# A change to a kernel

A Trainium2 kernel in Tile. Each change is traced through the code before it is run; then its result is given, and at the end why.

## The inputs

From the reference program:

~~~python
D_MODEL = 2048
BATCH = 1
SEQ = 512
DEPTH = 1
CHUNK = 64
QUERY_BLOCK = 128
D_MIX = D_MODEL
SB_WIDTH = D_MIX // 2
SB_HEADS = 8
SB_HEAD_DIM = SB_WIDTH // SB_HEADS
GLA_VALUE_WIDTH = D_MIX - SB_WIDTH
GLA_HEADS = 4
GLA_KEY_WIDTH = GLA_VALUE_WIDTH // 2
GLA_HEAD_K = GLA_KEY_WIDTH // GLA_HEADS
GLA_HEAD_V = GLA_VALUE_WIDTH // GLA_HEADS
GLA_GATE_RANK = 16
GLA_GATE_TAU = 16.0
NORM_EPS = 1e-6
SPLIT_SIZES = (SB_WIDTH, SB_WIDTH, SB_WIDTH, SB_WIDTH,
               GLA_KEY_WIDTH, GLA_KEY_WIDTH, GLA_VALUE_WIDTH,
               GLA_VALUE_WIDTH, GLA_GATE_RANK)
IN_WIDTH = sum(SPLIT_SIZES)
kernel_name = "hybrid_stickbreaking_gla_block"
_drawn_inputs = setup_inputs
def setup_inputs(seed: int = 0) -> dict:
    key = jax.random.key(seed)
    ks = jax.random.split(key, 11)
    f32 = jnp.float32
    x = jax.random.normal(ks[0], (BATCH, SEQ, D_MODEL), f32)
    norm_gain = 1.0 + 0.02 * jax.random.normal(ks[1], (DEPTH, D_MODEL), f32)
    w_in = jax.random.normal(ks[2], (DEPTH, D_MODEL, IN_WIDTH), f32) * D_MODEL ** -0.5
    sb_q_gain = 1.0 + 0.02 * jax.random.normal(ks[3], (DEPTH, SB_HEAD_DIM), f32)
    sb_k_gain = 1.0 + 0.02 * jax.random.normal(ks[4], (DEPTH, SB_HEAD_DIM), f32)
    sb_o_gain = 1.0 + 0.02 * jax.random.normal(ks[5], (DEPTH, SB_WIDTH), f32)
    gla_w_alpha = jax.random.normal(ks[6], (DEPTH, GLA_GATE_RANK, GLA_KEY_WIDTH), f32) * GLA_GATE_RANK ** -0.5
    gla_b_alpha = 0.1 * jax.random.normal(ks[7], (DEPTH, GLA_KEY_WIDTH), f32)
    gla_o_gain = 1.0 + 0.02 * jax.random.normal(ks[8], (DEPTH, GLA_VALUE_WIDTH), f32)
    w_out = jax.random.normal(ks[9], (DEPTH, D_MIX, D_MODEL), f32) * (0.5 * D_MIX ** -0.5)
    return {"x": x, "norm_gain": norm_gain, "w_in": w_in, "sb_q_gain": sb_q_gain,
            "sb_k_gain": sb_k_gain, "sb_o_gain": sb_o_gain, "gla_w_alpha": gla_w_alpha,
            "gla_b_alpha": gla_b_alpha, "gla_o_gain": gla_o_gain, "w_out": w_out}
def setup_inputs(seed=0):
    import zlib
    import numpy as np
    out = dict(_drawn_inputs(seed))
    spreads = {}
    factors = {'norm_gain': 5.157,
     'sb_q_gain': 8.0,
     'sb_k_gain': 8.0,
     'sb_o_gain': 8.0,
     'gla_b_alpha': 6.373,
     'gla_o_gain': 8.0}
    for name, (base, spread) in spreads.items():
        noise = np.random.default_rng([zlib.crc32(name.encode()), seed]).standard_normal(out[name].shape)
        drawn = base * np.exp(spread * noise) if base else spread * noise
        out[name] = __import__('jax').numpy.asarray(drawn.astype(out[name].dtype))
    for name, factor in factors.items():
        out[name] = (out[name] * factor).astype(out[name].dtype)
    return out
~~~

## The kernel

This version passes the check below. Lines that stand in the diff are not repeated here, as marked.

~~~python
from contextlib import ExitStack
import concourse.bass as bass
import concourse.tile as tile
from concourse import mybir
from concourse._compat import with_exitstack
F32 = mybir.dt.float32
F32R = mybir.dt.float32r
AF = mybir.ActivationFunctionType
ALU = mybir.AluOpType
PSUM = bass.MemoryType.PSUM
P = 128
S = 512
D = 2048
NK = D // P
NB = S // P
KU = 2
NU = NK // KU
NG_IN = 14
NG_OUT = 4
SBH = 8
GH = 4
RANK = 16
EPS = 1e-6
# ... lines 24 to 119 stand in the diff
                    k = u * KU + i
                    js = slice(j * P, (j + 1) * P)
                    first, last = k == 0, k == NK - 1
                    if tmajor:
                        terms = [(a_hi[k][:, js], hi[:, i, :]), (a_hi[k][:, js], lo[:, i, :]),
                                 (a_lo[k][:, js], hi[:, i, :])]
                    else:
# ... lines 127 to 293 stand in the diff
            nc.gpsimd.affine_select(out=sp[:, ds], in_=sp[:, ds], compare_op=ALU.is_gt, fill=0.0,
                                    base=0, pattern=[[-1, P]], channel_multiplier=1)
        cs = wk(f"cs_{tag}")
        nc.vector.tensor_tensor_scan(cs[:, ::-1], rst[:, ::-1], sp[:, ::-1], 0.0, ALU.mult, ALU.add)
        nc.vector.tensor_tensor(cs, ps, cs, ALU.subtract)
        for d in diag:
            ds = slice(d * P, (d + 1) * P)
# ... lines 301 to 396 stand in the diff
    t = w.reshape(NK, P, n, S)
    if order is not None:
        t = t[order]
    t = t.reshape(NU, KU, P, n, S).transpose(3, 0, 2, 1, 4)
    return np.ascontiguousarray(t)
def kernel(x, norm_gain, w_in, sb_q_gain, sb_k_gain, sb_o_gain, gla_w_alpha,
           gla_b_alpha, gla_o_gain, w_out):
    import numpy as np
    import concourse.bacc as bacc
    from concourse.bass_utils import run_bass_kernel_spmd
    a = np.asarray
    w = a(w_in)[0]
    rows = [a(norm_gain)[0].reshape(16, P), a(sb_q_gain)[0].reshape(1, P), a(sb_k_gain)[0].reshape(1, P),
# ... lines 410 to 415 stand in the diff
        "vecs": np.ascontiguousarray(np.concatenate(rows, 0).T),
        "w_out": _tiled(a(w_out)[0], list(range(8, 16)) + list(range(8))),
    }
    nc = bacc.Bacc("TRN2", target_bir_lowering=False, num_devices=1)
    args = [nc.dram_tensor(f"in_{k}", v.shape, mybir.dt.from_np(v.dtype), kind="ExternalInput").ap()
            for k, v in arrays.items()]
    o = nc.dram_tensor("out_0", (S, D), F32, kind="ExternalOutput").ap()
    with tile.TileContext(nc) as tc:
        body(tc, *args, o)
    r = run_bass_kernel_spmd(nc, [{f"in_{k}": v for k, v in arrays.items()}], core_ids=[0])
    return r.results[0]["out_0"].reshape(1, S, D)
~~~

## The check

Each version is built for the chip and then run in the instruction-level simulator with its race detector on. The run must end, and the outputs must be finite and agree with the reference within bounds. A version can fail by a data race, a semaphore race, a deadlock, NaN or inf, wrong values, a read of memory that it has not written, or a refusal by the build. The simulator fills memory that was never written with NaN and refuses most reads of bytes that still belong to an earlier tile. Tile gives a tile its slot at its first write; tiles of one tag take their slots in the order in which the code first writes them, while other ready work may be reordered; a deadlock over slots is found when the kernel is built. The race detector takes semaphore waits and drains, with what follows from them, as order. Queue order serves between TensorE's matmuls and transposes, except in the row-tile case below; on another engine it does not order a compute instruction's write after an earlier compute instruction's read, whatever the distance. It also counts as data races, when nothing orders them, two engines on one PSUM bank and 32-partition quadrant, reads included; two matmuls from different row tiles of one tiling mode into one bank and quadrant; and two Pool instructions in which different Q7 cores both read or both write the same 16 partitions, the cores being counted from each operand's start partition. A wait on an engine's compute instruction covers its earlier compute instructions. Most reads of SBUF or PSUM bytes last written under another tensor's name are refused, padding included.

## Change 1, to the kernel above

~~~diff
--- before.py
+++ after.py
@@ -24,96 +24,107 @@
 INV_TAU = 1.0 / 16.0
 HD_SCALE = float(P) ** -0.5
 V_NG, V_GQ, V_GK, V_GO, V_BA, V_GGO, NV = 0, 16, 17, 18, 26, 30, 38
+NWK, NWT, NRING = 8, 6, 26
+URGENT = 1500
+LAT_W = 12.0
+class Sides:
+    def __init__(self):
+        self.t = 0.0
+        self.chains = []
+    def spawn(self, gen):
+        c = [gen, None, self.t]
+        self.chains.append(c)
+        self.advance(c)
+    def advance(self, c):
+        try:
+            y = next(c[0])
+        except StopIteration:
+            self.chains.remove(c)
+            return
+        c[1], c[2] = (y, self.t) if callable(y) else (None, self.t + y)
+    def step(self):
+        for c in self.chains:
+            if c[2] <= self.t and (c[1] is None or c[1]()):
+                self.advance(c)
+                return
+    def until(self, cond):
+        while not cond():
+            t = self.t
+            self.step()
+            if self.t == t:
+                self.t += 0.5
+    def idle(self):
+        return not self.chains
 @with_exitstack
-def body(ctx: ExitStack, tc: tile.TileContext, x, w_in, w_lr, w_alpha, vecs, w_out, out):
+def body(ctx: ExitStack, tc: tile.TileContext, x, xT, w_in, w_lr, w_alpha, vecs, w_out, out):
     nc = tc.nc
-    nc.scalar.preload_act_table_set("natural_log_exp_and_others")
     const = ctx.enter_context(tc.tile_pool(name="const", bufs=1))
     hpool = ctx.enter_context(tc.tile_pool(name="hpool", bufs=1))
     wpool = ctx.enter_context(tc.tile_pool(name="wpool", bufs=1))
     work = ctx.enter_context(tc.tile_pool(name="work", bufs=1))
     small = ctx.enter_context(tc.tile_pool(name="small", bufs=1))
+    ring = ctx.enter_context(tc.tile_pool(name="ring", bufs=1))
     pacc = ctx.enter_context(tc.tile_pool(name="pacc", bufs=4, space=PSUM))
     pside = ctx.enter_context(tc.tile_pool(name="pside", bufs=4, space=PSUM))
+    ctx.enter_context(tc.manual_schedule(engines={mybir.EngineType.PE}))
+    side = Sides()
+    def mm(o, l, r, **kw):
+        n = r.free_size()
+        slow = 4.0 if l.dtype == F32 or n < 256 else 1.0
+        side.t += n * slow * 0.422e-3
+        nc.tensor.matmul(o, l, r, **kw)
+    def transpose(o, i):
+        side.t += 0.109
+        nc.tensor.transpose(o, i, ident)
     def ptile(name):
         return pside.tile([P, S], F32, name=name, tag="side")
-    def wk(name, dt=F32, bufs=None):
-        return work.tile([P, S], dt, name=name, tag="wk", bufs=8)
+    def wk(name, dt=F32):
+        return work.tile([P, S], dt, name=name, tag="wk", bufs=NWK)
+    held = [0]
+    def rt(name, dt=F32):
+        held[0] += 1
+        assert held[0] <= NRING, name
+        return ring.tile([P, S], dt, name=name, tag="ring", bufs=NRING)
+    def drop(n):
+        held[0] -= n
+    def room(n):
+        return lambda: held[0] + n <= NRING
+    def spl(name):
+        return work.tile([P, S], F32R, name=name, tag="spl", bufs=8)
     def sm(name, n):
         return small.tile([P, n], F32, name=name, tag=f"sm{n}", bufs=16)
-    ident = const.tile([P, P], F32, name="ident")
-    nc.gpsimd.memset(ident, 1.0)
-    nc.gpsimd.affine_select(out=ident, in_=ident, compare_op=ALU.is_equal, fill=0.0,
-                            base=0, pattern=[[-1, P]], channel_multiplier=1)
-    ones = const.tile([P, S], F32, name="ones")
-    nc.gpsimd.memset(ones, 1.0)
-    blk = const.tile([P, S], F32, name="blk")
-    nc.gpsimd.memset(blk, 1.0)
-    nc.gpsimd.memset(blk.rearrange("p (b c) -> p b c", b=NB)[:, :, 0:1], 0.0)
-    rstB = const.tile([P, S], F32, name="rstB")
-    nc.gpsimd.memset(rstB, 1.0)
-    nc.gpsimd.memset(rstB[:, 383:384], 0.0)
-    rstC = const.tile([P, S], F32, name="rstC")
-    nc.gpsimd.memset(rstC, 1.0)
-    nc.gpsimd.memset(rstC[:, 255:256], 0.0)
-    h_hi = [hpool.tile([P, S], F32R, name=f"h_hi{k}") for k in range(NK)]
-    h_lo = [hpool.tile([P, S], F32R, name=f"h_lo{k}") for k in range(NK)]
-    def rstd_of(ss, n, d, tag):
-        v = sm(f"v_{tag}", n)
-        nc.vector.tensor_scalar(v, ss, 1.0 / d, EPS, ALU.mult, ALU.add)
-        y = sm(f"y_{tag}", n)
-        nc.scalar.activation(y, v, AF.Ln)
-        nc.scalar.activation(y, y, AF.Exp, scale=-0.5)
-        t = sm(f"t_{tag}", n)
-        nc.vector.tensor_tensor(t, y, y, ALU.mult)
-        nc.vector.scalar_tensor_tensor(t, t, -0.5, v, ALU.mult, ALU.mult)
-        r = sm(f"r_{tag}", n)
-        nc.vector.scalar_tensor_tensor(r, t, 1.5, y, ALU.add, ALU.mult)
-        return r
-    with tc.tile_pool(name="xpool", bufs=1) as xpool:
-        xs = []
-        for j in range(NB):
-            xt = xpool.tile([P, D], F32, name=f"x{j}")
-            nc.sync.dma_start(xt, x[j * P:(j + 1) * P, :])
-            xs.append(xt)
-        vec = const.tile([P, NV], F32, name="vec")
-        nc.scalar.dma_start(vec, vecs)
-        junk = xpool.tile([P, D], F32, name="junk")
-        for j in range(NB):
-            ss = sm(f"ssx{j}", 1)
-            nc.scalar.activation(junk, xs[j], AF.Square, accum_out=ss)
-            r = rstd_of(ss, 1, D, f"x{j}")
-            nc.vector.tensor_scalar(xs[j], xs[j], r, None, ALU.mult)
-        for k in range(NK):
-            ps = ptile(f"xT{k}")
-            for j in range(NB):
-                nc.tensor.transpose(ps[:, j * P:(j + 1) * P], xs[j][:, k * P:(k + 1) * P], ident)
-            g = vec[:, V_NG + k:V_NG + k + 1]
-            nc.scalar.activation(h_hi[k], ps, AF.Copy, scale=g)
-            nc.vector.scalar_tensor_tensor(h_lo[k], ps, g, h_hi[k].bitcast(F32), ALU.mult, ALU.subtract)
-        lr_st = xpool.tile([P, NK, RANK], F32, name="lr_st")
-        nc.scalar.dma_start(lr_st, w_lr)
-        lr_w = xpool.tile([P, NK, P], F32R, name="lr_w")
-        nc.gpsimd.memset(lr_w.bitcast(F32), 0.0)
-        nc.scalar.copy(lr_w[:, :, 0:RANK], lr_st)
-        nc.vector.tensor_tensor(lr_w[:, :, RANK:2 * RANK], lr_st, lr_w[:, :, 0:RANK].bitcast(F32), ALU.subtract)
-        ps = ptile("lr_ps")
-        for k in range(NK):
-            nc.tensor.matmul(ps, lr_w[:, k, :], h_hi[k], start=k == 0, stop=False)
-            nc.tensor.matmul(ps, lr_w[:, k, :], h_lo[k], start=False, stop=k == NK - 1)
-        lrT = wk("lrT")
-        nc.scalar.copy(lrT, ps)
+    def urgent():
+        return tc.high_priority(offset=URGENT)
+    turn = [0]
+    def evac(dst, src, scale=None):
+        turn[0] ^= 1
+        if turn[0]:
+            if scale is None:
+                nc.scalar.copy(dst, src)
+            else:
+                nc.scalar.activation(dst, src, AF.Copy, scale=scale)
+        elif scale is None:
+            nc.vector.tensor_copy(dst, src)
+        else:
+            nc.vector.tensor_scalar(dst, src, scale, None, ALU.mult)
+    def blocked(ap, n=NB):
+        return ap.rearrange("p (b c) -> p b c", b=n)
+    def spread(ap, n, c):
+        return ap.rearrange("p (b o) -> p b o", o=1).broadcast_to([P, n, c])
     def weight_unit(src, tag):
-        st = wpool.tile([P, KU, S], F32, name=f"st_{tag}", tag="st", bufs=3)
-        nc.sync.dma_start(st, src)
-        hi = wpool.tile([P, KU, S], F32R, name=f"hi_{tag}", tag="hi", bufs=3)
-        nc.scalar.copy(hi, st)
-        lo = wpool.tile([P, KU, S], F32R, name=f"lo_{tag}", tag="lo", bufs=3)
-        nc.vector.tensor_tensor(lo, st, hi.bitcast(F32), ALU.subtract)
+        with urgent():
+            st = wpool.tile([P, KU, S], F32, name=f"st_{tag}", tag="st", bufs=2)
+            nc.sync.dma_start(st, src)
+            hi = wpool.tile([P, KU, S], F32R, name=f"hi_{tag}", tag="hi", bufs=3)
+            nc.scalar.copy(hi, st)
+            lo = wpool.tile([P, KU, S], F32R, name=f"lo_{tag}", tag="lo", bufs=3)
+            nc.vector.tensor_tensor(lo, st, hi.bitcast(F32), ALU.subtract)
         return hi, lo
-    def product(src, a_hi, a_lo, tmajor, tag):
+    def product(src, a_hi, a_lo, tmajor, tag, before=None):
         acc = [pacc.tile([P, S], F32, name=f"acc_{tag}_{j}", tag="acc") for j in range(4)]
         for u in range(NU):
+            if before is not None:
+                before(u)
             hi, lo = weight_unit(src[u], f"{tag}_{u}")
             for j in range(4):
                 for i in range(KU):
@@ -127,167 +138,297 @@
                         terms = [(hi[:, i, js], a_hi[k]), (hi[:, i, js], a_lo[k]),
                                  (lo[:, i, js], a_hi[k])]
                     for n, (l, r) in enumerate(terms):
-                        nc.tensor.matmul(acc[j], l, r, start=first and n == 0, stop=last and n == 2)
+                        mm(acc[j], l, r, start=first and n == 0, stop=last and n == 2)
+                if u < NU - 1 or j == 3:
+                    side.step()
         return acc
-    wa = work.tile([P, S], F32, name="wa")
-    nc.gpsimd.memset(wa, 0.0)
-    nc.scalar.dma_start(wa[0:RANK, :], w_alpha)
-    nc.scalar.dma_start(wa[RANK:2 * RANK, :], w_alpha)
-    ring = ctx.enter_context(tc.tile_pool(name="ring", bufs=1))
-    def rt(name, dt=F32):
-        return ring.tile([P, S], dt, name=name, tag="ring", bufs=34)
-    qe, ke, amid = [], [], []
-    for h in range(GH):
-        ps = ptile(f"lg{h}")
-        nc.tensor.matmul(ps, wa[:, h * P:(h + 1) * P], lrT, start=True, stop=True)
-        lg = wk(f"lgs{h}")
-        nc.scalar.activation(lg, ps, AF.Identity, bias=vec[:, V_BA + h:V_BA + h + 1])
-        e = wk(f"lge{h}")
-        nc.scalar.activation(e, lg, AF.Abs)
-        nc.scalar.activation(e, e, AF.Exp, scale=-1.0)
-        nc.scalar.activation(e, e, AF.Ln, bias=1.0)
-        nc.vector.scalar_tensor_tensor(lg, lg, 0.0, e, ALU.min, ALU.subtract)
-        cum = wk(f"cum{h}")
-        nc.vector.tensor_tensor_scan(cum, blk, lg, 0.0, ALU.mult, ALU.add)
-        cum3 = cum.rearrange("p (b c) -> p b c", b=NB)
-        am = sm(f"amid{h}", NB)
-        nc.scalar.activation(am.rearrange("p (b o) -> p b o", o=1), cum3[:, :, 63:64], AF.Exp, scale=INV_TAU)
-        cp = wk(f"cp{h}")
-        cp3 = cp.rearrange("p (b c) -> p b c", b=NB)
-        nc.vector.tensor_tensor(cp3, cum3, cum3[:, :, 63:64].broadcast_to([P, NB, P]), ALU.subtract)
-        qe_h, ke_h = rt(f"qe{h}"), rt(f"ke{h}")
-        nc.scalar.activation(qe_h, cp, AF.Exp, scale=INV_TAU)
-        nc.scalar.activation(ke_h, cp, AF.Exp, scale=-INV_TAU)
-        qe.append(qe_h), ke.append(ke_h), amid.append(am)
+    with urgent():
+        nc.scalar.preload_act_table_set("natural_log_exp_and_others")
+    vec = const.tile([P, NV], F32, name="vec")
+    with urgent():
+        nc.scalar.dma_start(vec, vecs)
+    h_hi = [hpool.tile([P, S], F32R, name=f"h_hi{k}") for k in range(NK)]
+    h_lo = [hpool.tile([P, S], F32R, name=f"h_lo{k}") for k in range(NK)]
+    def load_h(u):
+        with urgent():
+            for k in range(u * KU, (u + 1) * KU):
+                xk = ring.tile([P, S], F32, name=f"xk{k}", tag="ring", bufs=NRING)
+                nc.sync.dma_start(xk, xT[k * P:(k + 1) * P, :])
+                g = vec[:, V_NG + k:V_NG + k + 1]
+                nc.scalar.activation(h_hi[k], xk, AF.Copy, scale=g)
+                nc.vector.scalar_tensor_tensor(h_lo[k], xk, g, h_hi[k].bitcast(F32), ALU.mult, ALU.subtract)
+    ident = const.tile([P, P], F32, name="ident")
+    nc.gpsimd.memset(ident, 1.0)
+    nc.gpsimd.affine_select(out=ident, in_=ident, compare_op=ALU.is_equal, fill=0.0,
+                            base=0, pattern=[[-1, P]], channel_multiplier=1)
+    runs = const.tile([P, 2 * S], F32, name="runs")
+    nc.gpsimd.memset(runs, 1.0)
+    nc.gpsimd.memset(runs[:, S - 1:S], 0.0)
+    whole = runs[:, S:2 * S]
+    rstB = runs[:, P:P + S]
+    rstC = runs[:, 2 * P:2 * P + S]
+    ones = runs[:, S:S + P]
+    def rsqrt(v, n, tag):
+        y = sm(f"y_{tag}", n)
+        nc.scalar.activation(y, v, AF.Ln)
+        nc.scalar.activation(y, y, AF.Exp, scale=-0.5)
+        t = sm(f"t_{tag}", n)
+        nc.vector.tensor_tensor(t, y, y, ALU.mult)
+        nc.vector.scalar_tensor_tensor(t, t, -0.5, v, ALU.mult, ALU.mult)
+        r = sm(f"r_{tag}", n)
+        nc.vector.scalar_tensor_tensor(r, t, 1.5, y, ALU.add, ALU.mult)
+        return r
+    def rstd_of(ss, n, d, tag):
+        v = sm(f"v_{tag}", n)
+        nc.vector.tensor_scalar(v, ss, 1.0 / d, EPS, ALU.mult, ALU.add)
+        return rsqrt(v, n, tag)
+    rstd = const.tile([P, NB], F32, name="rstd")
+    rstd2 = const.tile([P, NB], F32, name="rstd2")
+    rbc = const.tile([P, S], F32, name="rbc")
+    gqs = const.tile([P, 1], F32, name="gqs")
+    gk = vec[:, V_GK:V_GK + 1]
+    def x_norm():
+        ss16 = sm("ssx", 16)
+        for j in range(NB):
+            for i in range(4):
+                xt = wk(f"xt{j}_{i}")
+                with urgent():
+                    nc.sync.dma_start(xt, x[j * P:(j + 1) * P, i * S:(i + 1) * S])
+                    nc.scalar.activation(xt, xt, AF.Square, accum_out=ss16[:, j * 4 + i:j * 4 + i + 1])
+        ss4 = sm("ssx4", NB)
+        nc.vector.tensor_reduce(ss4, blocked(ss16), mybir.AxisListType.X, ALU.add)
+        nc.vector.tensor_copy(rstd, rstd_of(ss4, NB, D, "x"))
+        nc.vector.scalar_tensor_tensor(rstd2, rstd, 1.0 / P, rstd, ALU.mult, ALU.mult)
+        nc.vector.tensor_scalar(gqs, vec[:, V_GQ:V_GQ + 1], HD_SCALE, None, ALU.mult)
+        dgs = []
+        for j in range(NB):
+            dg = work.tile([P, P], F32, name=f"dg{j}", tag="dg", bufs=2)
+            nc.vector.tensor_scalar(dg, ident, rstd[:, j:j + 1], None, ALU.mult)
+            dgs.append(dg)
+            if j % 2:
+                yield 22.0 if j == 1 else 1.0
+                if j == 1:
+                    ps = ptile("rbc_ps")
+                for jj in (j - 1, j):
+                    mm(ps[:, jj * P:(jj + 1) * P], ones, dgs[jj], start=True, stop=True)
+        nc.vector.tensor_copy(rbc, ps)
+        done.add("rbc")
+    done = set()
+    qe, ke, gm = [], [], []
+    def decays():
+        lr_st = wk("lr_st")
+        nc.sync.dma_start(lr_st[:, 0:NK * RANK], w_lr)
+        wa = rt("wa")
+        nc.gpsimd.memset(wa, 0.0)
+        nc.sync.dma_start(wa[0:RANK, :], w_alpha)
+        nc.sync.dma_start(wa[RANK:2 * RANK, :], w_alpha)
+        blk = rt("blk")
+        nc.gpsimd.memset(blk, 1.0)
+        nc.gpsimd.memset(blocked(blk)[:, :, 0:1], 0.0)
+        lws = []
+        for q in range(4):
+            lw = spl(f"lr_w{q}")
+            nc.gpsimd.memset(lw.bitcast(F32), 0.0)
+            lw4 = blocked(lw)
+            src = lr_st[:, q * 4 * RANK:(q + 1) * 4 * RANK].rearrange("p (k r) -> p k r", k=4)
+            nc.scalar.copy(lw4[:, :, 0:RANK], src)
+            nc.vector.tensor_tensor(lw4[:, :, RANK:2 * RANK], src, lw4[:, :, 0:RANK].bitcast(F32), ALU.subtract)
+            lws.append(lw)
+        yield 8.0
+        yield lambda: "rbc" in done
+        ps = ptile("lr_ps")
+        for k in range(NK):
+            w = lws[k // 4][:, (k % 4) * P:(k % 4 + 1) * P]
+            mm(ps, w, h_hi[k], start=k == 0, stop=False)
+            mm(ps, w, h_lo[k], start=False, stop=k == NK - 1)
+            if k % 4 == 3 and k < NK - 1:
+                yield 0.0
+        lrT = wk("lrT")
+        nc.vector.tensor_tensor(lrT, ps, rbc, ALU.mult)
+        yield 2.5
+        for h in range(GH):
+            ps = ptile(f"lg{h}")
+            mm(ps, wa[:, h * P:(h + 1) * P], lrT, start=True, stop=True)
+            lg = wk(f"lgs{h}")
+            nc.scalar.activation(lg, ps, AF.Identity, bias=vec[:, V_BA + h:V_BA + h + 1])
+            e = wk(f"lge{h}")
+            nc.scalar.activation(e, lg, AF.Abs)
+            nc.scalar.activation(e, e, AF.Exp, scale=-1.0)
+            nc.scalar.activation(e, e, AF.Ln, bias=1.0)
+            nc.vector.scalar_tensor_tensor(lg, lg, 0.0, e, ALU.min, ALU.subtract)
+            cum = e
+            nc.vector.tensor_tensor_scan(cum, blk, lg, 0.0, ALU.mult, ALU.add)
+            mid = blocked(cum)[:, :, 63:64]
+            am = sm(f"amid{h}", NB)
+            nc.scalar.activation(am.rearrange("p (b o) -> p b o", o=1), mid, AF.Exp, scale=INV_TAU)
+            cp = lg
+            nc.vector.tensor_tensor(blocked(cp), blocked(cum), mid.broadcast_to([P, NB, P]), ALU.subtract)
+            qe_h, ke_h = rt(f"qe{h}"), rt(f"ke{h}")
+            nc.scalar.activation(qe_h, cp, AF.Exp, scale=INV_TAU)
+            nc.scalar.activation(ke_h, cp, AF.Exp, scale=-INV_TAU)
+            g = sm(f"gm{h}", 3)
+            nc.vector.tensor_tensor(g.rearrange("p (b o) -> p b o", o=1), blocked(qe_h)[:, 0:3, P - 1:P],
+                                    am[:, 1:4].rearrange("p (b o) -> p b o", o=1), ALU.mult)
+            nc.vector.scalar_tensor_tensor(qe_h, qe_h, HD_SCALE, rbc, ALU.mult, ALU.mult)
+            nc.vector.tensor_tensor(ke_h, ke_h, rbc, ALU.mult)
+            qe.append(qe_h), ke.append(ke_h), gm.append(g)
+            if h == GH - 1:
+                drop(2)
+            if h < GH - 1:
+                yield 3.0
+        done.add("decays")
+    def by_token(src, tag, before=None):
+        acc = product(src, h_hi, h_lo, True, tag, before)
+        v = []
+        side.until(room(NB))
+        for j in range(NB):
+            t = rt(f"{tag}_{j}")
+            with urgent():
+                evac(t, acc[j], rstd[:, j:j + 1])
+            v.append(t)
+        return v
+    def decayed(src, f, tag):
+        acc = product(src, h_hi, h_lo, False, tag)
+        r = []
+        side.until(room(1))
+        for h in range(GH):
+            t = rt(f"{tag}d{h}")
+            with urgent():
+                nc.vector.tensor_tensor(t, acc[h], f[h], ALU.mult)
+            drop(1)
+            r.append(t)
+        return r
     onT = [None] * 16
-    acc = product(w_in[8], h_hi, h_lo, False, "gq")
-    qd = []
-    for h in range(GH):
-        t = rt(f"qd{h}")
-        nc.vector.scalar_tensor_tensor(t, acc[h], HD_SCALE, qe[h], ALU.mult, ALU.mult)
-        qd.append(t)
-    acc = product(w_in[9], h_hi, h_lo, False, "gk")
-    ki = []
-    for h in range(GH):
-        t = rt(f"ki{h}")
-        nc.vector.tensor_tensor(t, acc[h], ke[h], ALU.mult)
-        ki.append(t)
-    scT, kin, gm = [], [], []
-    for h in range(GH):
-        ps = ptile(f"sc{h}")
-        for b in range(NB):
-            bs = slice(b * P, (b + 1) * P)
-            nc.tensor.matmul(ps[:, bs], ki[h][:, bs], qd[h][:, bs], start=True, stop=True)
-        t = rt(f"scT{h}")
-        nc.scalar.copy(t, ps)
-        nc.gpsimd.affine_select(out=t.rearrange("p (b c) -> p b c", b=NB), in_=t.rearrange("p (b c) -> p b c", b=NB),
-                                compare_op=ALU.is_ge, fill=0.0, base=0, pattern=[[0, NB], [1, P]], channel_multiplier=-1)
-        scT.append(t)
+    def gla_keys(h, kin):
+        yield 3.0
+        yield room(1)
         ps = ptile(f"kt{h}")
         for b in range(NB - 1):
             bs = slice(b * P, (b + 1) * P)
-            nc.tensor.transpose(ps[:, bs], ki[h][:, bs], ident)
+            transpose(ps[:, bs], ki[h][:, bs])
         t = rt(f"kin{h}")
         nc.vector.tensor_copy(t[:, :3 * P], ps[:, :3 * P])
-        kin.append(t)
-        g = sm(f"gm{h}", 3)
-        last = qe[h].rearrange("p (b c) -> p b c", b=NB)[:, 0:3, P - 1:P]
-        nc.vector.tensor_tensor(g.rearrange("p (b o) -> p b o", o=1), last,
-                                amid[h][:, 1:4].rearrange("p (b o) -> p b o", o=1), ALU.mult)
-        gm.append(g)
-    def gla_head(h, v):
+        kin[h] = t
+    def gla_head(h):
+        v = gv[h // 2]
         vs = slice((h % 2) * 256, (h % 2) * 256 + 256)
-        m = [None]
-        kv0 = ptile(f"kv{h}_0")
-        kv1 = ptile(f"kv{h}_1")
+        yield 3.0
+        yield lambda: h < 2 or onT[8 + 2 * (h - 2)] is not None
+        kv0, kv1 = ptile(f"kv{h}_0"), ptile(f"kv{h}_1")
         kvs = [kv0[:, 0:256], kv0[:, 256:512], kv1[:, 0:256]]
         for b in range(3):
-            nc.tensor.matmul(kvs[b], kin[h][:, b * P:(b + 1) * P], v[b][:, vs], start=True, stop=True)
+            mm(kvs[b], kin[h][:, b * P:(b + 1) * P], v[b][:, vs], start=True, stop=True)
+        drop(1)
+        m = [None]
         for b in range(3):
-            t = work.tile([P, 256], F32, name=f"m{h}_{b}", tag="mst", bufs=6)
+            t = work.tile([P, 256], F32, name=f"m{h}_{b}", tag="mst", bufs=4)
             if b == 0:
                 nc.vector.tensor_scalar(t, kvs[b], gm[h][:, b:b + 1], None, ALU.mult)
             else:
                 nc.vector.tensor_tensor(t, kvs[b], m[b], ALU.add)
                 nc.vector.tensor_scalar(t, t, gm[h][:, b:b + 1], None, ALU.mult)
             m.append(t)
-        on = rt(f"on{h}a"), rt(f"on{h}b")
+        yield 0.0
+        ps = ptile(f"sc{h}")
+        for b in range(NB):
+            bs = slice(b * P, (b + 1) * P)
+            mm(ps[:, bs], ki[h][:, bs], qd[h][:, bs], start=True, stop=True)
+        drop(1)
+        sc = wk(f"scT{h}")
+        nc.scalar.copy(sc, ps)
+        nc.gpsimd.affine_select(out=blocked(sc), in_=blocked(sc), compare_op=ALU.is_ge, fill=0.0,
+                                base=0, pattern=[[0, NB], [1, P]], channel_multiplier=-1)
+        yield 6.0
+        ss = sm(f"sso{h}", NB)
+        on = []
         for half in range(2):
             o = ptile(f"o{h}_{half}")
-            ss = sm(f"sso{h}_{half}", 2)
-            junk = wk(f"jo{h}_{half}")
             for c in range(2):
                 b = half * 2 + c
                 bs = slice(b * P, (b + 1) * P)
                 oc = o[:, c * 256:(c + 1) * 256]
-                nc.tensor.matmul(oc, scT[h][:, bs], v[b][:, vs], start=True, stop=b == 0)
+                mm(oc, sc[:, bs], v[b][:, vs], start=True, stop=b == 0)
                 if b > 0:
-                    nc.tensor.matmul(oc, qd[h][:, bs], m[b], start=False, stop=True)
-                nc.scalar.activation(junk[:, c * 256:(c + 1) * 256], oc, AF.Square, accum_out=ss[:, c:c + 1])
-            r = rstd_of(ss, 2, 256, f"o{h}_{half}")
-            nc.vector.tensor_tensor(on[half].rearrange("p (c v) -> p c v", c=2), o.rearrange("p (c v) -> p c v", c=2),
-                                    r.rearrange("p (c o) -> p c o", o=1).broadcast_to([P, 2, 256]), ALU.mult)
+                    mm(oc, qd[h][:, bs], m[b], start=False, stop=True)
+            t = wk(f"on{h}_{half}")
+            evac(t, o)
+            for c in range(2):
+                b = half * 2 + c
+                junk = work.tile([P, 256], F32, name=f"jo{h}_{b}", tag="junk", bufs=1)
+                nc.scalar.activation(junk, t[:, c * 256:(c + 1) * 256], AF.Square, accum_out=ss[:, b:b + 1])
+            on.append(t)
+            if half == 0:
+                yield 0.0
+        drop(5 if h % 2 else 1)
+        r = rstd_of(ss, NB, 256, f"o{h}")
+        for half in range(2):
+            nc.vector.tensor_tensor(blocked(on[half], 2), blocked(on[half], 2),
+                                    spread(r[:, half * 2:half * 2 + 2], 2, 256), ALU.mult)
+        yield 10.0
+        yield room(2)
         for e in range(2):
             ps = ptile(f"ot{h}_{e}")
             for b in range(NB):
-                nc.tensor.transpose(ps[:, b * P:(b + 1) * P],
-                                    on[b // 2][:, (b % 2) * 256 + e * P:(b % 2) * 256 + (e + 1) * P], ident)
+                transpose(ps[:, b * P:(b + 1) * P],
+                          on[b // 2][:, (b % 2) * 256 + e * P:(b % 2) * 256 + (e + 1) * P])
             t = rt(f"gonT{h}_{e}")
             et = h * 2 + e
-            nc.scalar.activation(t, ps, AF.Copy, scale=vec[:, V_GGO + et:V_GGO + et + 1])
+            evac(t, ps, vec[:, V_GGO + et:V_GGO + et + 1])
             onT[8 + et] = t
-    for g2 in range(2):
-        acc = product(w_in[10 + g2], h_hi, h_lo, True, f"gv{g2}")
-        v = []
-        for b in range(NB):
-            t = rt(f"gv{g2}_{b}")
-            nc.scalar.copy(t, acc[b])
-            v.append(t)
-        for h in (2 * g2, 2 * g2 + 1):
-            gla_head(h, v)
-    gqs = const.tile([P, 1], F32, name="gqs")
-    nc.vector.tensor_scalar(gqs, vec[:, V_GQ:V_GQ + 1], HD_SCALE, None, ALU.mult)
-    gk = vec[:, V_GK:V_GK + 1]
-    def qk_normed(acc, gain, tag):
+    def normed(src, gain, tag, ts):
+        acc = product(src, h_hi, h_lo, True, tag)
         ns = []
+        side.until(room(NB))
+        ss = sm(f"ss_{tag}", 16)
         for j in range(NB):
-            ss = sm(f"ss_{tag}{j}", 4)
-            junk = wk(f"jq_{tag}{j}")
+            t = rt(f"n_{tag}{j}")
+            with urgent():
+                evac(t, acc[j])
             for h in range(4):
-                hs = slice(h * P, (h + 1) * P)
-                nc.scalar.activation(junk[:, hs], acc[j][:, hs], AF.Square, accum_out=ss[:, h:h + 1])
-            r = rstd_of(ss, 4, P, f"{tag}{j}")
-            t = wk(f"n_{tag}{j}")
-            nc.vector.tensor_tensor(t.rearrange("p (h d) -> p h d", h=4), acc[j].rearrange("p (h d) -> p h d", h=4),
-                                    r.rearrange("p (h o) -> p h o", o=1).broadcast_to([P, 4, P]), ALU.mult)
+                junk = work.tile([P, P], F32, name=f"jq_{tag}{j}{h}", tag="junkq", bufs=1)
+                nc.scalar.activation(junk, t[:, h * P:(h + 1) * P], AF.Square,
+                                     accum_out=ss[:, j * 4 + h:j * 4 + h + 1])
             ns.append(t)
-        his, los, f0s = [], [], []
-        for h in range(4):
-            ps = ptile(f"T_{tag}{h}")
-            for j in range(NB):
-                nc.tensor.transpose(ps[:, j * P:(j + 1) * P], ns[j][:, h * P:(h + 1) * P], ident)
-            hi, lo = rt(f"hi_{tag}{h}", F32R), rt(f"lo_{tag}{h}", F32R)
-            nc.scalar.activation(hi, ps, AF.Copy, scale=gain)
-            f0 = work.tile([P, P], F32, name=f"f0_{tag}{h}", tag="f0", bufs=10)
-            nc.vector.tensor_scalar(f0, ps[:, 0:P], gain, None, ALU.mult)
-            nc.vector.scalar_tensor_tensor(lo, ps, gain, hi.bitcast(F32), ALU.mult, ALU.subtract)
-            his.append(hi), los.append(lo), f0s.append(f0)
-        return his, los, f0s
+        v = sm(f"v_{tag}", 16)
+        nc.vector.tensor_tensor(blocked(v), blocked(ss), spread(rstd2, NB, 4), ALU.mult)
+        nc.vector.tensor_scalar(v, v, EPS, None, ALU.add)
+        r = rsqrt(v, 16, tag)
+        nc.vector.tensor_tensor(blocked(r), blocked(r), spread(rstd, NB, 4), ALU.mult)
+        for j in range(NB):
+            nc.vector.tensor_tensor(blocked(ns[j]), blocked(ns[j]), spread(r[:, j * 4:j * 4 + 4], 4, P), ALU.mult)
+        def turned():
+            yield 16.0
+            for h in range(4):
+                yield room(1)
+                ps = ptile(f"T_{tag}{h}")
+                for j in range(NB):
+                    transpose(ps[:, j * P:(j + 1) * P], ns[j][:, h * P:(h + 1) * P])
+                t = rt(f"t_{tag}{h}")
+                evac(t, ps, gain)
+                ts.append(t)
+                yield 0.0
+            drop(4)
+        side.spawn(turned())
+    def split(t, tag):
+        hi, lo = spl(f"hi_{tag}"), spl(f"lo_{tag}")
+        nc.vector.tensor_copy(hi, t)
+        nc.vector.tensor_tensor(lo, t, hi.bitcast(F32), ALU.subtract)
+        return hi, lo, t
     def scores(ps, q, k, tb):
         (qh, ql, qf), (kh, kl, kf) = q, k
         if tb == 0:
-            nc.tensor.matmul(ps, qf, kf, start=True, stop=True)
+            mm(ps, qf[:, 0:P], kf[:, 0:P], start=True, stop=True)
             return
         ts, n = slice(tb * P, (tb + 1) * P), (tb + 1) * P
-        nc.tensor.matmul(ps, qh[:, ts], kh[:, :n], start=True, stop=False)
-        nc.tensor.matmul(ps, qh[:, ts], kl[:, :n], start=False, stop=False)
-        nc.tensor.matmul(ps, ql[:, ts], kh[:, :n], start=False, stop=True)
-    def weights(ps, diag, rst, tag):
+        mm(ps, qh[:, ts], kh[:, :n], start=True, stop=False)
+        mm(ps, qh[:, ts], kl[:, :n], start=False, stop=False)
+        mm(ps, ql[:, ts], kh[:, :n], start=False, stop=True)
+    def weights(ps, diag, rst, tag, w):
         e = wk(f"e_{tag}")
         nc.scalar.activation(e, ps, AF.Abs)
         nc.scalar.activation(e, e, AF.Exp, scale=-1.0)
         nc.scalar.activation(e, e, AF.Ln, bias=1.0)
-        sp = wk(f"sp_{tag}")
+        sp = e
         nc.vector.scalar_tensor_tensor(sp, ps, 0.0, e, ALU.max, ALU.add)
         for d in diag:
             ds = slice(d * P, (d + 1) * P)
@@ -301,96 +442,144 @@
             nc.gpsimd.affine_select(out=cs[:, ds], in_=cs[:, ds], compare_op=ALU.is_gt, fill=-1e30,
                                     base=0, pattern=[[-1, P]], channel_multiplier=1)
         nc.scalar.activation(cs, cs, AF.Exp)
+        yield LAT_W
         pt = ptile(f"wT_{tag}")
         for b in range(4):
             bs = slice(b * P, (b + 1) * P)
-            nc.tensor.transpose(pt[:, bs], cs[:, bs], ident)
-        w = wk(f"w_{tag}")
-        nc.scalar.copy(w, pt)
-        return w
-    def head_out(h, wts, v):
+            transpose(pt[:, bs], cs[:, bs])
+        evac(w, pt)
+    live = [0, 0]
+    def attention(g, qT, kT, v):
+        yield lambda: len(kT) == 4 and len(qT) == 4 and len(v) == 4
+        def bank(ps, diag, rst, tag, ready):
+            live[0] += 1
+            live[1] += 1
+            w = work.tile([P, S], F32, name=f"w_{tag}", tag="wT", bufs=NWT)
+            yield from weights(ps, diag, rst, tag, w)
+            live[0] -= 1
+            ready.append(w)
+        def blocks(w, lo, n):
+            return [w[:, (lo + i) * P:(lo + i + 1) * P] for i in range(n)]
+        def outs(h, n, c, ab):
+            yield lambda: len(c) == 1 and len(ab) == 2
+            yield 2.5
+            wts = [blocks(ab[1], 3, 1), blocks(c[0], 2 * n, 2), blocks(ab[1], 0, 3), blocks(ab[0], 0, 4)]
+            yield from head_out(h, wts, v, 2 + n)
+        free = lambda: live[0] < 3 and live[1] < NWT
+        for hp in range(2):
+            qk = []
+            for n in range(2):
+                h = 2 * hp + n
+                qk.append((split(qT[h], f"q{g}{h}"), split(kT[h], f"k{g}{h}")))
+            yield 4.0
+            yield free
+            ps = ptile(f"zC{g}{hp}")
+            for n in range(2):
+                scores(ps[:, n * 256:(n + 1) * 256], *qk[n], 1)
+            c = []
+            side.spawn(bank(ps, [1, 3], rstC, f"C{g}{hp}", c))
+            for n in range(2):
+                t = f"{g}{hp}{n}"
+                ab = []
+                yield free
+                ps = ptile(f"zA{t}")
+                scores(ps, *qk[n], 3)
+                side.spawn(bank(ps, [3], whole, f"A{t}", ab))
+                yield free
+                ps = ptile(f"zB{t}")
+                scores(ps[:, 0:384], *qk[n], 2)
+                scores(ps[:, 384:512], *qk[n], 0)
+                drop(2)
+                side.spawn(bank(ps, [2, 3], rstB, f"B{t}", ab))
+                side.spawn(outs(4 * g + 2 * hp + n, n, c, ab))
+    def head_out(h, wts, v, frees):
         hs = slice((h % 4) * P, (h % 4 + 1) * P)
         ps = ptile(f"a{h}")
         ss = sm(f"ssa{h}", 4)
-        junk = wk(f"ja{h}")
         for tb in range(NB):
             ts = slice(tb * P, (tb + 1) * P)
             for sb in range(tb + 1):
-                nc.tensor.matmul(ps[:, ts], wts[tb][sb], v[sb][:, hs], start=sb == 0, stop=sb == tb)
-            nc.scalar.activation(junk[:, ts], ps[:, ts], AF.Square, accum_out=ss[:, tb:tb + 1])
+                mm(ps[:, ts], wts[tb][sb], v[sb][:, hs], start=sb == 0, stop=sb == tb)
+        live[1] -= frees
+        if h % 4 == 3:
+            drop(4)
+        an = wk(f"an{h}")
+        evac(an, ps)
+        for tb in range(NB):
+            junk = work.tile([P, P], F32, name=f"ja{h}{tb}", tag="junkq", bufs=1)
+            nc.scalar.activation(junk, an[:, tb * P:(tb + 1) * P], AF.Square, accum_out=ss[:, tb:tb + 1])
         r = rstd_of(ss, 4, P, f"a{h}")
-        an = wk(f"an{h}")
-        nc.vector.tensor_tensor(an.rearrange("p (h d) -> p h d", h=4), ps.rearrange("p (h d) -> p h d", h=4),
-                                r.rearrange("p (h o) -> p h o", o=1).broadcast_to([P, 4, P]), ALU.mult)
+        nc.vector.tensor_tensor(blocked(an), blocked(an), spread(r, NB, P), ALU.mult)
+        yield 9.0
+        yield room(1)
         pt = ptile(f"aT{h}")
         for tb in range(NB):
             ts = slice(tb * P, (tb + 1) * P)
-            nc.tensor.transpose(pt[:, ts], an[:, ts], ident)
+            transpose(pt[:, ts], an[:, ts])
         t = rt(f"aonT{h}")
-        nc.scalar.activation(t, pt, AF.Copy, scale=vec[:, V_GO + h:V_GO + h + 1])
+        evac(t, pt, vec[:, V_GO + h:V_GO + h + 1])
         onT[h] = t
-    def blocks(w, lo, n):
-        return [w[:, (lo + i) * P:(lo + i + 1) * P] for i in range(n)]
+    def start(u):
+        load_h(u)
+        if u == 3:
+            side.spawn(x_norm())
+        elif u == 4:
+            side.spawn(decays())
+    gv = [by_token(w_in[10], "gv0", start)]
+    gv.append(by_token(w_in[11], "gv1"))
+    ki = decayed(w_in[9], ke, "gk")
+    kin = [None] * GH
+    for h in range(GH):
+        side.spawn(gla_keys(h, kin))
+    qd = decayed(w_in[8], qe, "gq")
+    for h in range(GH):
+        side.spawn(gla_head(h))
     for g in range(2):
-        acc = product(w_in[0 + g], h_hi, h_lo, True, f"sq{g}")
-        qh, ql, qf = qk_normed(acc, gqs, f"q{g}")
-        acc = product(w_in[2 + g], h_hi, h_lo, True, f"sk{g}")
-        kh, kl, kf = qk_normed(acc, gk, f"k{g}")
-        acc = product(w_in[4 + g], h_hi, h_lo, True, f"sv{g}")
-        v = []
-        for j in range(NB):
-            t = rt(f"sv{g}_{j}")
-            nc.scalar.copy(t, acc[j])
-            v.append(t)
-        for hp in range(2):
-            hh = (2 * hp, 2 * hp + 1)
-            qs = [(qh[i], ql[i], qf[i]) for i in hh]
-            ks = [(kh[i], kl[i], kf[i]) for i in hh]
-            wts = [[None] * 4, [None] * 4]
-            for n in range(2):
-                t = f"{g}{hp}{n}"
-                ps = ptile(f"zA{t}")
-                scores(ps, qs[n], ks[n], 3)
-                wts[n][3] = blocks(weights(ps, [3], ones, f"A{t}"), 0, 4)
-                ps = ptile(f"zB{t}")
-                scores(ps[:, 0:384], qs[n], ks[n], 2)
-                scores(ps[:, 384:512], qs[n], ks[n], 0)
-                w = weights(ps, [2, 3], rstB, f"B{t}")
-                wts[n][2], wts[n][0] = blocks(w, 0, 3), blocks(w, 3, 1)
-            ps = ptile(f"zC{g}{hp}")
-            scores(ps[:, 0:256], qs[0], ks[0], 1)
-            scores(ps[:, 256:512], qs[1], ks[1], 1)
-            w = weights(ps, [1, 3], rstC, f"C{g}{hp}")
-            wts[0][1], wts[1][1] = blocks(w, 0, 2), blocks(w, 2, 2)
-            for n in range(2):
-                head_out(4 * g + 2 * hp + n, wts[n], v)
+        qT, kT, v = [], [], []
+        normed(w_in[0 + g], gqs, f"q{g}", qT)
+        normed(w_in[2 + g], gk, f"k{g}", kT)
+        side.spawn(attention(g, qT, kT, v))
+        v.extend(by_token(w_in[4 + g], f"sv{g}"))
     m_hi, m_lo = [None] * 16, [None] * 16
     for gi, e0 in ((12, 8), (13, 12), (6, 0), (7, 4)):
         acc = product(w_in[gi], h_hi, h_lo, False, f"g{gi}")
         for j in range(4):
             et = e0 + j
+            z = wk(f"gz{et}")
+            with urgent():
+                nc.vector.tensor_tensor(z, acc[j], rbc, ALU.mult)
             e = wk(f"ge{et}")
-            nc.scalar.activation(e, acc[j], AF.Abs)
+            nc.scalar.activation(e, z, AF.Abs)
             nc.scalar.activation(e, e, AF.Exp, scale=-1.0)
             nc.scalar.activation(e, e, AF.Ln, bias=1.0)
-            nc.vector.scalar_tensor_tensor(e, acc[j], 0.0, e, ALU.min, ALU.subtract)
+            nc.vector.scalar_tensor_tensor(e, z, 0.0, e, ALU.min, ALU.subtract)
             nc.scalar.activation(e, e, AF.Exp)
-            nc.vector.tensor_tensor(e, acc[j], e, ALU.mult)
+            nc.vector.tensor_tensor(e, z, e, ALU.mult)
+            assert onT[et] is not None, et
             nc.vector.tensor_tensor(e, e, onT[et], ALU.mult)
-            hi, lo = rt(f"mh{et}", F32R), rt(f"ml{et}", F32R)
+            drop(1)
+            hi = rt(f"mh{et}", F32R)
+            lo = rt(f"ml{et}", F32R) if et >= 8 else spl(f"ml{et}")
             nc.scalar.copy(hi, e)
             nc.vector.tensor_tensor(lo, e, hi.bitcast(F32), ALU.subtract)
             m_hi[et], m_lo[et] = hi, lo
+    assert side.idle()
     order = [8, 9, 10, 11, 12, 13, 14, 15, 0, 1, 2, 3, 4, 5, 6, 7]
     mh, ml = [m_hi[i] for i in order], [m_lo[i] for i in order]
     for g in range(NG_OUT):
         cs = slice(g * S, (g + 1) * S)
-        acc = product(w_out[g], mh, ml, True, f"o{g}")
+        xr = []
+        def residual(u):
+            if 2 <= u < 2 + NB:
+                j = u - 2
+                t = wk(f"xr{g}_{j}")
+                tc.keep_in_program_order(nc.sync.dma_start(t, x[j * P:(j + 1) * P, cs]))
+                xr.append(t)
+        acc = product(w_out[g], mh, ml, True, f"o{g}", residual)
         for j in range(NB):
-            xr = wk(f"xr{g}_{j}")
-            nc.scalar.dma_start(xr, x[j * P:(j + 1) * P, cs])
-            nc.vector.tensor_tensor(xr, acc[j], xr, ALU.add)
-            nc.sync.dma_start(out[j * P:(j + 1) * P, cs], xr)
+            with urgent():
+                nc.vector.tensor_tensor(xr[j], acc[j], xr[j], ALU.add)
+            nc.scalar.dma_start(out[j * P:(j + 1) * P, cs], xr[j])
 def _tiled(w, order=None):
     import numpy as np
     n = w.shape[1] // S
@@ -410,6 +599,7 @@
             a(sb_o_gain)[0].reshape(8, P), a(gla_b_alpha)[0].reshape(4, P), a(gla_o_gain)[0].reshape(8, P)]
     arrays = {
         "x": np.ascontiguousarray(a(x)[0]),
+        "xT": np.ascontiguousarray(a(x)[0].T),
         "w_in": _tiled(w[:, :NG_IN * S]),
         "w_lr": np.ascontiguousarray(w[:, NG_IN * S:].reshape(NK, P, RANK).transpose(1, 0, 2)),
         "w_alpha": np.ascontiguousarray(a(gla_w_alpha)[0]),
~~~

### Trace

1. Hunks, in order.
   - Header: `Sides` runs generators against a PE time counter. `body` gains `xT`, and PE goes to `manual_schedule`.
   - Pools: `wk` 8, `ring` 34→26 with a `held` count, new `spl` 8, `st` 3→2.
   - `product` calls `side.step()`.
   - Prologue: `load_h` writes `h_hi`/`h_lo` from `xT` times gain only; `runs` replaces four masks; `x_norm` yields `rstd`, `rstd2`, `rbc`.
   - `decays`, `gla_keys`, `gla_head`, `turned`, `attention` and `outs` become chains; tags `dg` 2, `mst` 6→4, `junk` 1, `junkq` 1, `wT` 6.
   - Gates use `z = acc*rbc`, and half of `ml` goes to `spl`. Residual loads move into the output product.
   - Host: array `xT`.

2. Masks. `runs` is 1024 ones with a zero at 511. `rstB = runs[:, P:P + S]` has it at 511-128=383, and `rstC` at 511-256=255, both as before. `whole` and `ones` start at 512 and hold only ones. All 1024 columns are memset.

3. Is the postponed norm algebraically right? `rbc` is ones^T times diag(rstd), so column c holds rstd of token c on every partition. It multiplies `lrT`, `qe_h`, `ke_h` and `z`; `gv`/`sv` take `rstd[:, j:j+1]` in token-major form. For q/k, `v = ss*rstd2+EPS` with `rstd2 = rstd*rstd/P`, and then `r*rstd`. That is the old mean square and scale. `gm` reads `qe_h` before `qe_h` is overwritten with `rbc`, so it stays a pure decay. The numbers agree.

4. Who writes `rstd` before gv0's evacuation? `start(3)` spawns `x_norm`, which emits `rstd` before its first yield. `rbc` comes 22 time units after about 15.6, so at gv0's end or in gv1; `decays` waits with `yield lambda: "rbc" in done`. By then `load_h(7)` (time about 36) is emitted, so `h_hi[15]` exists before the `lr_ps` matmuls. `ke` is read after the gk product, two full products (about 41.5 each) after gv0. Closed.

5. SBUF bytes per partition, small tiles rounded to 32. Const 512+4096+160+32+32+2048+32=6912. hpool 65536. wpool 8192+12288+12288=32768. work: wk 16384, spl 16384, wT 12288, mst 4096, dg 1024, junk 1024, junkq 512, total 51712. ring 53248. small: sm3 512, sm4 512, sm16 1024, total 2048. Sum 212224. The earlier kernel by the same count is 8896+65536+36864+29696+69632+2048=212672. The limit is about 208 KiB (about 212,800), so it fits, and below the old sum. Without rounding it is 211580, also under.

6. Ring count. After decays 2+8 less 2 is 8; gv0 and gv1 make 16; gk swaps ke for ki (16); four `kin` make 20; gq swaps (20). Each pair of heads returns 10, so all 20 go and 8 `gonT` come. Group 0: 8+4+4+4=20; each head's pair of q/k returns 2. Group 1 start: 8+4 `aonT`+12=24, falling as attention drops. Gates et>=8 are drop 1, add 2: final 16 m tiles + 8 `aonT` = 24, then et<8 is net zero. At gate 12 attention 1 has had a product's time, so about 20+4. Below 26, and the assertion does not trip on these estimates. The `xk` tiles are uncounted, but each dies in its own loop trip before the ring is full.

7. `spl`: decays use 4, one `hp` uses 2 heads x 2 x 2 = 8, all read by PE before the next `hp` splits. The gates' 8 `ml` come three and four products after attention 1 begins. Its banks take about 4 rounds of 12, so its splits should be dead.

8. Can `mst` deadlock with 4 slots? Head 0 takes m0_0..m0_2, all needed until its `o` matmuls. Head 0 then yields 6.0, and head 1's kv phase is emitted: m1_0 takes slot 4, and m1_1 needs m0_0's slot. That is freed by the half-0 matmul `mm(oc, qd[h][:, bs], m[b], ...)`, later in code. PE in program order meets kv1, sc1, then o0_0; none of these reads m1_1. PSUM side slots: kv1a, kv1b held, sc1, o0_0: exactly 4. o0_0 runs, m0_0 frees, m1_1 is written; sc1 is copied out and its bank serves o0_1; that frees m0_1, and m1_2 follows. Vector is not on the manual list, so other ready work passes the blocked write. No cycle. Heads 2 and 3 are held by the `onT` lambda until heads 0 and 1 finish.

9. `wk` peak. Heads: sc + on0 for two, up to 6. Attention: two waiting `cs` plus `e` and a third `cs`, plus one or two `an`, about 6; gates add 2 when three `cs` wait, giving 7. Output groups hold 4 `xr`. Within 8.

10. `wT`: `live[1] < NWT` caps it at 6. Head n frees 2+n, so C is released by n=1, which follows n=0 in the chain list. A is spawned before B with the same latency, so `ab[0]` is A, and `blocks(ab[1], 3, 1)` picks B's tb=0 block. `outs` needs only C, A, B, so a full six still drains.

11. PSUM. Each `side` tile is one bank. Only `rbc_ps` and `lr_ps` live across yields. Groups in one bank use disjoint columns and end before the next starts; the Trainium skill's PSUM page says `first_mm` clears bits, not data, so finished columns stay. Same-bank accesses by different engines go through Tile's dependencies. Every column read is written: `kt` reads only `:3 * P`.

12. Operands. Vector takes at most one PSUM tensor: `kvs[b], m[b]`; `acc[h], f[h]`; `ps, rbc` comply. Pool touches only SBUF. In-place `sp = e`, `cum = e`, `cp = lg` are elementwise or read a different source.

13. `dma_start(lr_st[:, 0:NK * RANK], w_lr)` pairs [128,256] with [128,16,16]. Element counts and order match; whether the builder wants equal shapes is not visible, and the Trainium skill does not say. `tensor_reduce(ss4, blocked(ss16), X, add)` is likewise a new call whose argument order cannot be checked here.

14. Residual: `xr[j]` loads at u=2..5 and is read after the product; the add and store follow by tile dependencies. The final order list is unchanged.

15. Weighing: no fault is established. The riskiest access is the over-subscribed `mst` tag under PE program order, closed by the half-0 matmul on `m[b]` that needs nothing of head 1. Residual doubt lies in the chain timing and the two builder questions. The forecast is a pass.

Verdict before the run: it passes the check (chance of passing: 77 in 100).

### Result

The version passed the check.

## Why change 1 passed

A near version deadlocked:

~~~text
DeadlockException: Deadlock detected!
Tile hi_k1_1_3284 (needed by I-3285, InstTensorCopy from kernel.py::109) is waiting for a slot of tag 'hi' of pool 'wpool' (bufs=3); all of that tag's slots are held by hi_k1_0_3197, hi_q1_6_2984, hi_q1_7_3073.
Tile st_k1_3_3399 (needed by I-3400, InstDMACopy from kernel.py::107) is waiting for a slot of tag 'st' of pool 'wpool' (bufs=2); all of that tag's slots are held by st_k1_1_3282, st_k1_2_3351.
Tile zB011_3015 (needed by I-3016, InstMatmult from kernel.py::72) is waiting for a slot of tag 'side' of pool 'pside' (bufs=4); all of that tag's slots are held by zA010_2978, zA011_3005, zB010_2994, zC01_2965.
[cut]
~~~

From that version to this one (the hunks that bear on the fault; 23 others are left out):

~~~diff
--- before.py
+++ after.py
@@ -33,22 +33,25 @@
         self.chains = []
     def spawn(self, gen):
-        self.chains.append([gen, None, self.t])
-    def step(self, budget=1):
-        for c in list(self.chains):
-            gen, cond, ready = c
-            if ready > self.t or (cond is not None and not cond()):
-                continue
-            try:
-                y = next(gen)
-            except StopIteration:
-                self.chains.remove(c)
-                continue
-            if callable(y):
-                c[1], c[2] = y, self.t
-            else:
-                c[1], c[2] = None, self.t + y
-            budget -= 1
-            if budget == 0:
+        c = [gen, None, self.t]
+        self.chains.append(c)
+        self.advance(c)
+    def advance(self, c):
+        try:
+            y = next(c[0])
+        except StopIteration:
+            self.chains.remove(c)
+            return
+        c[1], c[2] = (y, self.t) if callable(y) else (None, self.t + y)
+    def step(self):
+        for c in self.chains:
+            if c[2] <= self.t and (c[1] is None or c[1]()):
+                self.advance(c)
                 return
+    def until(self, cond):
+        while not cond():
+            t = self.t
+            self.step()
+            if self.t == t:
+                self.t += 0.5
     def idle(self):
         return not self.chains
~~~

The easiest place to break is a score tile in `attention`. Each score tile takes one of four `side` slots, and PE runs in program order, so the gate `free = lambda: live[0] < 3 and live[1] < NWT` must count every bank emitted. `live` rises only inside `bank`. It counts in time because `spawn` now ends with `self.advance(c)`: the bank runs at once to `yield LAT_W`, raising both counters and emitting all readers of its score tile.

In the near version `spawn` only appended. `attention` stood earlier in the chain list, so each step advanced it again, with `free` looking at stale counters. The ids show this: zC01_2965, six score matmuls, six product matmuls, zA010_2978; zB010_2994, four and six, zA011_3005; three and six, zB011_3015. No bank instruction fits between. The fifth tile's I-3016 found the four `side` slots held by the other four, and the `hi` and `st` waits lie behind it.

Why those four tiles' readers, emitted later, could not run is in the cut part; likely they waited for `wk` slots held for PE work behind I-3016. The ring reservations changed too, but the printed message names no ring tile. The rule is in the message and the code.

On a chip. No chip run of this version is shown, and a pass in the simulator leaves that open.

The trace in hindsight. The forecast was right. Step 10 came nearest: its "`live[1] < NWT` caps it at 6" holds only because `spawn` advances the bank at once, which no step says. Step 11's "Only `rbc_ps` and `lr_ps` live across yields" rests on that same line, also unnamed. Step 15 put the main risk in `mst`; the near run broke over `side` slots in `attention`, which step 10 did not count.

One detail is false: step 1 says that `runs` replaces four masks, but it replaces three (`ones`, `rstB` and `rstC`), while `blk` is now a ring tile written in `decays`, one of the two that step 6 drops. The sums of step 5, 212224 and 212672, recount. Steps 6, 7 and 9 rest on estimated timing; step 6 leaves out the `room` waits that hold the ring count. The pass settles step 13's two builder doubts, the fit of the pools and the absence of a slot cycle.

To carry over. When a generator scheduler emits into an in-order engine and gates emission on a counter, check that the counter rises, and that the readers of a pooled tile are emitted, before the gate can be tested again.
